# A change to a kernel

A Trainium2 kernel in raw Bass. Each change is traced through the code before it is run; then its result is given, and at the end why.

## The inputs

From the reference program:

~~~python
D_MODEL = 1024
BATCH = 1
SEQ = 512
DEPTH = 2
N_MIXERS = 2
N_POOL_GROUPS = 4
POOL_GROUP = D_MODEL // N_POOL_GROUPS
POOL_WINDOWS = (2, 4, 8, 16)
N_HEADS = 16
QK_NOPE = 64
QK_ROPE = 32
V_HEAD = 64
Q_LORA = D_MODEL // 4
KV_LORA = D_MODEL // 8
ROPE_THETA = 10000.0
D_FF = 11 * D_MODEL // 4
Q_BLOCK = 128
EPS = 1e-6
N_MOD = 9
N_POOL_LAYERS = (DEPTH + 1) // 2
N_MLA_LAYERS = DEPTH // 2
ATTN_SCALE = (QK_NOPE + QK_ROPE) ** -0.5
HEAD_DIM = 64
SB_HEADS = 8
SB_WIDTH = SB_HEADS * HEAD_DIM
NSA_HEADS = 8
NSA_KV_HEADS = 2
NSA_GROUP = NSA_HEADS // NSA_KV_HEADS
NSA_WIDTH = NSA_HEADS * HEAD_DIM
NSA_KV_WIDTH = NSA_KV_HEADS * HEAD_DIM
NSA_BRANCHES = 3
CMP_LEN = 32
CMP_STRIDE = 16
CMP_HIDDEN = 256
SEL_BLOCK = 64
SEL_TOP_N = 8
WINDOW = 512
NORM_EPS = 1e-6
FORCED_BONUS = 1e4
NEG_INF = -1e30
N_IN = 4 * SB_WIDTH + NSA_WIDTH + 6 * NSA_KV_WIDTH + NSA_BRANCHES * NSA_HEADS + NSA_WIDTH + 2 * D_MODEL
_drawn_inputs = setup_inputs
def setup_inputs(seed=0):
    out = dict(first_inputs(seed))
    for name, value in second_inputs(seed + 1).items():
        if name != "x":
            out[name + "_2"] = value
    return out
def setup_inputs(seed=0):
    import zlib
    import numpy as np
    out = dict(_drawn_inputs(seed))
    spreads = {}
    factors = {'pool_b': 3.956,
     'mla_q_norm': 6.183,
     'norm_g_2': 8.0,
     'q_norm_g_2': 8.0,
     'k_norm_g_2': 8.0,
     'cmp_pe_2': 8.0,
     'cmp_b1_2': 8.0}
    for name, (base, spread) in spreads.items():
        noise = np.random.default_rng([zlib.crc32(name.encode()), seed]).standard_normal(out[name].shape)
        drawn = base * np.exp(spread * noise) if base else spread * noise
        out[name] = __import__('jax').numpy.asarray(drawn.astype(out[name].dtype))
    for name, factor in factors.items():
        out[name] = (out[name] * factor).astype(out[name].dtype)
    return out
~~~

## The kernel

This version passes the check below. Parts that the changes do not touch are left out, as marked.

~~~python
from contextlib import ExitStack
import numpy as np
import concourse.bass as bass
from concourse import mybir
ALU = mybir.AluOpType
ACT = mybir.ActivationFunctionType
AXX = mybir.AxisListType.X
F32 = mybir.dt.float32
F32R = mybir.dt.float32r
I32 = mybir.dt.int32
P = 128
D = 1024
S = 512
NC = D // P
# ... lines 15 to 17 left out
RAW, RING, LEAD = 2, 4, 2
# ... lines 19 to 26 left out
class Signal:
    def __init__(self, sem):
        self.sem, self.values, self.planned, self.given = sem, {}, 0, 0
    def plan(self, *labels):
        for label in labels:
            assert label not in self.values, label
            self.planned += 1
            self.values[label] = self.planned
    def plan_loop(self, label, total):
        self.values[label] = self.planned
        self.planned += total
    def at(self, label):
        return self.values[label]
    def give(self, instruction, label):
        self.given += 1
        assert self.values[label] == self.given, (label, self.values[label], self.given)
        instruction.then_inc(self.sem, 1)
    def give_loop(self, label, total):
        assert self.values[label] == self.given, label
        self.given += total
class Chain:
    def __init__(self, engine, sem):
        self.engine, self.sem, self.n = engine, sem, 0
# ... lines 50 to 57 left out
class Columns:
    def __init__(self):
        self.at, self.n = {}, 0
    def add(self, name, n):
        self.at[name] = self.n
        self.n += n
def param_columns():
    c = Columns()
    for name, n in (("c", 8), ("ada_b", 144), ("norm_g", 96), ("pool_b", 8), ("pool_scale", 8),
                    ("q_norm", 2), ("kv_norm", 1), ("norm_g_2", 16), ("q_norm_2", 2),
                    ("k_norm_2", 6), ("cmp_b1", 8), ("cmp_pe", 64)):
        c.add(name, n)
# ... lines 70 to 73 left out
def kernel_program(nc, stream, ada, xT, params, consts, constsr, pool_band, mla_rope, rope_cst,
                   pos, w2, out, NU):
    col = param_columns()
    with ExitStack() as ctx:
        top = [(nc.sbuf_base + 63) // 64 * 64]
        def at(name, shape, dt=F32):
            size = 4 * int(np.prod(shape[1:]))
            made = nc.alloc_sbuf_tensor_at(name, shape, dt, offset=top[0])
            top[0] += (size + 31) // 32 * 32
            return made
# ... lines 84 to 88 left out
        sq = at("sq", [P, 2, S])
        std = at("std", [P, S])
        rstd = at("rstd", [P, S])
        ta_base = top[0]
        ta = at("ta", [P, 2, S])
        tb = at("tb", [P, 2, S])
# ... lines 95 to 119 left out
        ada_raw = at("ada_raw", [P, 2, D])
        ada_acc = at("ada_acc", [P, D])
        top[0] = region
        y_pool = at("y_pool", [P, NC, S])
        z_hi = at("z_hi", [P, 4, D], F32R)
        z_lo = at("z_lo", [P, 4, D], F32R)
        band = at("band", [P, 3, 4, BAND])
# ... lines 127 to 132 stand in the diff
        raw_loaded = [sem("raw_loaded%d" % i) for i in range(RAW)]
        ada_loaded = [sem("ada_loaded%d" % i) for i in range(2)]
        small_loaded = sem("small_loaded")
        x_loaded = sem("x_loaded")
        first_loaded = [sem("first_loaded%d" % i) for i in range(4)]
        stage_loaded = sem("stage_loaded")
        hi_ready, lo_ready = sem("hi_ready"), sem("lo_ready")
        ada_used, ada_sum, mod_ready = sem("ada_used"), sem("ada_sum"), sem("mod_ready")
        preloaded = sem("preloaded")
        stored = sem("stored")
        act_own, dve_own = sem("act_own"), sem("dve_own")
        prod = Signal(sem("products"))
        evac = Signal(sem("evacuated"))
        evac_hi = Signal(sem("evacuated_hi"))
        sq_ready = Signal(sem("squares"))
# ... lines 148 to 153 stand in the diff
        std_ready = Signal(sem("std_ready"))
        rstd_ready = Signal(sem("rstd_ready"))
        x_ready = Signal(sem("x_ready"))
        scaled = Signal(sem("scaled"))
        part_hi = Signal(sem("part_hi"))
        h_ready = Signal(sem("h_ready"))
        value = Signal(sem("values"))
# ... lines 161 to 172 left out
        def plan_norm(L, n):
            for c in range(n):
                sq_ready.plan((L, c))
                sums.plan((L, c))
# ... lines 177 to 181 left out
        def plan_pre(L):
            if L in FULL:
                for c in range(NC):
                    sq_ready.plan((L, "pre", c))
                    sums.plan((L, "pre", c))
                for signal in (roots, inverses, spread):
                    signal.plan((L, "pre"))
            for c in range(NC):
                scaled.plan((L, c))
                part_hi.plan((L, c))
                h_ready.plan((L, c))
        def plan_post(L):
            F = (L, "post")
# ... lines 195 to 201 stand in the diff
                for signal in (roots, inverses, spread):
                    signal.plan((F, which))
            for c in range(NC):
                x_ready.plan((L, c))
        def plan_ffn(L):
            own[L, "u"], own[L, "g"] = cur.u, cur.g
            plan_pre(L)
# ... lines 209 to 272 left out
        def split_lo_gpsimd(pool):
            first = own["by_gpsimd"]
# ... lines 275 to 278 left out
            pool.wait_ge(lo_ready, first)
            rounds = (NU - first) // RING
            with pool.Fori(0, rounds) as i:
                for k in range(RING):
                    one(i, first + k)
            for u in range(first + rounds * RING, NU):
                one(None, u)
        def three_passes(pe, dst, weights, moving, first=True, last=True, skip=False):
            n, total = 0, 3 * len(weights)
            for wi, mi in ((0, 0), (1, 0), (0, 1)):
                for w, m in zip(weights, moving):
                    mm = pe.matmul(dst, w[wi], m[mi], start=(first and n == 0),
# ... lines 291 to 301 left out
        def dense_first(pe, L, u, g, units, lag=4):
            for k in range(NC + lag):
                if k < NC:
                    pe.wait_ge(h_ready.sem, h_ready.at((L, k)))
                for m in range(units):
# ... lines 307 to 312 left out
                    mm = three_passes(pe, bank(g + m), unit_blocks(u + m, [c]), chunks_of(h_hi, h_lo, [c]),
                                      first=(c == 0), last=(c == NC - 1))
# ... lines 315 to 328 left out
        def norm_act(act, L, sources, n_of, width=S):
            for c, (src, wait) in enumerate(sources):
                if wait:
                    act.wait_ge(*wait)
                if c >= 2:
                    act.wait_ge(sums.sem, sums.at((L, c - 2)))
                v = sq_ready.at((L, c))
                sq_ready.give(act.activation(sq[:, v % 2, :width], src, ACT.Square), (L, c))
            act.wait_ge(sums.sem, sums.at((L, len(sources) - 1)))
            root_act(act, L, n_of, width)
        def root_act(act, L, n_of, width=S):
            if own[L, "before"] is not None:
                act.wait_ge(rstd_ready.sem, rstd_ready.at(own[L, "before"]))
            std_ready.give(act.activation(std[:, :width], psum[:, 7, :width], ACT.Sqrt,
                                          scale=1.0 / n_of, bias=eps[:, 0:1]), L)
        def norm_pe(pe, L, n, matrix, width=S):
            if own[L, "before"] is not None:
                pe.wait_ge(std_ready.sem, std_ready.at(own[L, "before"]))
            for c in range(n):
                v = sq_ready.at((L, c))
                pe.wait_ge(sq_ready.sem, v)
                sums.give(pe.matmul(psum[:, 7, :width], matrix, sq[:, v % 2, :width],
                                    start=(c == 0), stop=(c == n - 1)), (L, c))
        def norm_dve(dve, L, width=S):
            dve.wait_ge(std_ready.sem, std_ready.at(L))
            rstd_ready.give(dve.reciprocal(rstd[:, :width], std[:, :width]), L)
            dve.wait_ge(rstd_ready.sem, rstd_ready.at(L))
        def column_sums(pe, squares, b, column, first=False):
            for t in range(4):
                mm = pe.matmul(psum[:, b, column + t:column + t + 1], squares[:, t * P:(t + 1) * P], ones[:, 0:1],
                               start=(first and t == 0), stop=True, skip_group_check=True)
            return mm
# ... lines 361 to 366 left out
        def full_act(act, L, sources):
            for c, (src, wait) in enumerate(sources):
                if wait:
                    act.wait_ge(*wait)
                if c >= 2:
                    act.wait_ge(sums.sem, sums.at((L, "pre", c - 2)))
                sq_ready.give(act.activation(sq[:, c % 2], src, ACT.Square, scale=1.0 / 32), (L, "pre", c))
            act.wait_ge(sums.sem, sums.at((L, "pre", NC - 1)))
            roots.give(act.activation(stat[:, 3], psum[:, 4, 0:4], ACT.Sqrt, bias=eps[:, 0:1]), (L, "pre"))
        def full_pe(pe, L):
            for c in range(NC):
                pe.wait_ge(sq_ready.sem, sq_ready.at((L, "pre", c)))
                sums.give(column_sums(pe, sq[:, c % 2], 4, 0, first=(c == 0)), (L, "pre", c))
# ... lines 380 to 386 left out
        def pre_act(act, L, shift=None):
            for c in range(NC):
                act.wait_ge(scaled.sem, scaled.at((L, c)))
                if shift is None:
                    op = act.activation(h_hi[:, c], tb[:, c % 2], ACT.Copy)
                else:
                    op = act.activation(h_hi[:, c], tb[:, c % 2], ACT.Identity, bias=mod[:, shift, c:c + 1])
                part_hi.give(op, (L, c))
        def scale_dve(dve, L, c, columns):
            if c >= 2:
                dve.wait_ge(h_ready.sem, h_ready.at((L, c - 2)))
            scaled.give(dve.scalar_tensor_tensor(out=tb[:, c % 2], in0=X[:, c], scalar=columns[:, c:c + 1],
                                                 in1=psum[:, 5], op0=ALU.mult, op1=ALU.mult), (L, c))
        def low_dve(dve, L, c, shift):
            dve.wait_ge(part_hi.sem, part_hi.at((L, c)))
            if shift is None:
                op = dve.tensor_tensor(h_lo[:, c], tb[:, c % 2], h_hi[:, c].bitcast(F32), ALU.subtract)
            else:
                op = dve.scalar_tensor_tensor(out=h_lo[:, c], in0=tb[:, c % 2], scalar=mod[:, shift, c:c + 1],
                                              in1=h_hi[:, c].bitcast(F32), op0=ALU.add, op1=ALU.subtract)
            h_ready.give(op, (L, c))
        def column_dve(dve, own_order, to, gains, index, weight=1.0):
            dve.wait_ge(mod_ready, index + 1)
            own_order.step(dve.scalar_tensor_tensor(out=to[:], in0=mod[:, index], scalar=1.0, in1=gains,
                                                    op0=ALU.add, op1=ALU.mult))
            if weight != 1.0:
                own_order.step(dve.tensor_scalar(to[:], to[:], weight, None, ALU.mult))
        def pre_dve(dve, L, columns, shift=None):
            dve.wait_ge(spread.sem, spread.at((L, "pre")))
            scale_dve(dve, L, 0, columns)
            for c in range(NC):
                if c + 1 < NC:
                    scale_dve(dve, L, c + 1, columns)
                low_dve(dve, L, c, shift)
        def post_chunk_act(act, L, n, g, y, scale=1.0 / 32, bias=0.0):
# ... lines 422 to 435 stand in the diff
                sq_ready.give_loop(F, 2 * NC)
        def post_chunk_dve(dve, own_order, L, n, g, y):
            F = (L, "post")
            before = gathered.at(F)
            dve.wait_ge(prod.sem, prod.at(("g", g + n)))
            if L == "pool":
                b = col.at["pool_b"] + n
                op = dve.tensor_scalar(y[:, n], bank(g + n), par[:, b:b + 1], pool_col[:, 0, n:n + 1],
                                       ALU.add, ALU.mult)
# ... lines 445 to 448 left out
            if n:
                dve.wait_ge(gathered.sem, before + n)
            product = dve.scalar_tensor_tensor(out=rstd[:] if n == 0 else tb[:, 1], in0=X[:, n], scalar=2.0 / D,
                                               in1=y[:, n], op0=ALU.mult, op1=ALU.mult)
            if n == 0 or n == NC - 1:
                product.then_inc(gathered.sem, 1)
            else:
                own_order.step(product)
                added = dve.tensor_tensor(rstd[:], rstd[:], tb[:, 1], ALU.add)
                if L != "pool":
                    own_order.link(added)
                    dve.wait_ge(sq_ready.sem, sq_ready.at(F) + 2 * n + 2)
                    own_order.link(dve.tensor_tensor(std[:], std[:], sq[:, 0], ALU.add))
                    added = dve.tensor_tensor(tb[:, 0], tb[:, 0], sq[:, 1], ALU.add)
                added.then_inc(gathered.sem, 1)
            if n == NC - 1:
                gathered.give_loop(F, NC)
# ... lines 466 to 481 stand in the diff
            column_sums(pe, tb[:, 1], 7, 4)
            pe.wait_ge(sq_ready.sem, squares + 2 * NC)
# ... lines 484 to 495 stand in the diff
            roots.give(act.activation(stat[:, 1], psum[:, 4, 0:4], ACT.Sqrt, bias=eps[:, 0:1]), (F, "r"))
            if ahead is not None:
                split_hi(act, ahead)
            act.wait_ge(means.sem, means.at(F))
            roots.give(act.activation(stat[:, 3], stat[:, 0], ACT.Sqrt, bias=eps[:, 0:1]), (F, "s"))
            if ahead is not None:
                split_hi(act, ahead + 1)
        def post_dve(dve, own_order, L, y, after, columns, shift, ahead):
            F = (L, "post")
            dve.wait_ge(roots.sem, roots.at((F, "r")))
            inverses.give(dve.reciprocal(stat[:, 2], stat[:, 1]), (F, "r"))
            dve.wait_ge(inverses.sem, inverses.at((F, "r")))
            dve.wait_ge(sums.sem, sums.at((F, "z")))
            t = stat[:, 4]
            own_order.step(dve.tensor_tensor(t, stat[:, 2], psum[:, 7, 8:12], ALU.mult))
            own_order.step(dve.tensor_tensor(t, t, psum[:, 7, 4:8], ALU.add))
            own_order.step(dve.tensor_tensor(t, t, stat[:, 2], ALU.mult))
            own_order.step(dve.tensor_tensor(t, t, stat[:, 0], ALU.add))
            means.give(dve.tensor_scalar(stat[:, 0], t, 0.0, None, ALU.max), F)
            dve.wait_ge(roots.sem, roots.at((F, "s")))
            inverses.give(dve.reciprocal(stat[:, 5], stat[:, 3]), (F, "s"))
            dve.wait_ge(spread.sem, spread.at((F, "r")))
            moved = {}
            def move(c):
                own_order.link(dve.tensor_tensor(ta[:, c % 2], y[:, c], psum[:, 6], ALU.mult))
                moved[c] = own_order.n
            move(0)
            for c in range(NC):
# ... lines 524 to 528 left out
                x_ready.give(dve.tensor_tensor(X[:, c], X[:, c], ta[:, c % 2], ALU.add), (L, c))
                if c == 0:
                    dve.wait_ge(spread.sem, spread.at((F, "s")))
# ... lines 532 to 538 left out
        def ada_rows(dve, j, i, ks):
            for k in ks:
                t = NC * j + k
                if i is None:
                    if t % 4 == 0:
                        dve.wait_ge(first_loaded[t // 4], 16)
                    if t:
                        dve.wait_ge(ada_used, t)
                    src = ada_first[:, t]
                else:
                    dve.wait_ge(ada_loaded[k % 2], i * 64 + 16 * ((t - 2 * NC) // 2 + 1))
                    dve.wait_ge(ada_used, i * NC + t)
                    src = ada_raw[:, k % 2]
                if k == 0:
                    op = dve.tensor_scalar(ada_acc[:], src, silu_c[:, 0:1], None, ALU.mult)
                else:
                    op = dve.scalar_tensor_tensor(out=ada_acc[:], in0=src, scalar=silu_c[:, k:k + 1],
                                                  in1=ada_acc[:], op0=ALU.mult, op1=ALU.add)
                op.then_inc(ada_used, 1)
        def ada_close_pe(pe, j, i):
            if i is None:
                pe.wait_ge(ada_used, NC * j + NC)
                if j:
                    pe.wait_ge(mod_ready, j)
            else:
                pe.wait_ge(ada_used, i * NC + (NC * j + NC))
# ... lines 565 to 569 left out
        def ada_close_dve(dve, j, i):
            b = col.at["ada_b"]
            if i is None:
                dve.wait_ge(ada_sum, j + 1)
                dve.tensor_tensor(mod[:, j], psum[:, 6, 0:NC], par[:, b + NC * j:b + NC * (j + 1)],
                                  ALU.add).then_inc(mod_ready, 1)
            else:
                dve.wait_ge(ada_sum, i + (j + 1))
                dve.tensor_tensor(mod[:, bass.ds(i + j, 1), :].rearrange("p a n -> p (a n)"),
                                  psum[:, 6, 0:NC], par[:, bass.ds(i * NC + (b + NC * j), NC)],
                                  ALU.add).then_inc(mod_ready, 1)
# ... lines 581 to 605 left out
        def ffn_pe(pe, L, segments, j2):
# ... lines 607 to 618 left out
            for times, j in segments:
                with pe.Fori(0, times) as i:
# ... lines 621 to 631 left out
            for i in range(2):
                for n in range(4):
                    for m in range(3):
                        ks = range(8 * m, min(8 * m + 8, NF))
                        pe.wait_ge(lo_ready, i * 12 + (u1 + 3 * n + m + 1))
                        if m == 0:
                            pe.wait_ge(evac.sem, i * 4 + (g1 + n - 4 + 1))
                            if i:
                                pe.wait_ge(sq_ready.sem, sq_ready.at((L, "post")) + 2 * n + 1)
                        if i == 0 and n == 0 and m == 2:
                            pe.wait_ge(evac.sem, evac.at(("g", g1 - 1)))
                        three_passes(pe, bank(g1 + n), unit_blocks(u1 + 3 * n + m, range(len(ks))),
                                     chunks_of(a_hi, a_lo, ks), first=(m == 0),
# ... lines 645 to 649 left out
        def ffn_act(act, L, shift, segments):
# ... lines 651 to 658 left out
            def pair(i, q):
# ... lines 660 to 669 left out
                act.activation(ta[:, s], bank(g0 + 2 * q), ACT.Silu).then_inc(value.sem, 1)
                act.wait_ge(evac.sem, step(8, g0 + 2 * q + 1))
                dst = a_hi[:, q] if i is None else a_hi[:, bass.ds(i * 4 + q, 1), :].rearrange("p a n -> p (a n)")
                act.activation(dst, tb[:, s], ACT.Copy).then_inc(part_hi.sem, 1)
# ... lines 674 to 676 left out
            for times, j in segments:
                with act.Fori(0, times) as i:
# ... lines 679 to 692 left out
        def ffn_dve(dve, own_order, L, gains, mods, segments, j2):
# ... lines 694 to 701 left out
            def pair(i, q, j, rows):
# ... lines 703 to 715 left out
                dve.tensor_tensor(tb[:, s], ta[:, s], bank(g0 + 2 * q + 1), ALU.mult).then_inc(evac.sem, 1)
                dve.wait_ge(part_hi.sem, step(4, p0 + q + 1))
                f = slice(q, q + 1) if i is None else bass.ds(i * 4 + q, 1)
                dve.tensor_tensor(a_lo[:, f, :].rearrange("p a n -> p (a n)"), tb[:, s],
# ... lines 720 to 724 left out
            for times, j in segments:
                with dve.Fori(0, times) as i:
# ... lines 727 to 744 left out
        def pool_pe(pe, L):
            u, g = own[L, "u"], own[L, "g"]
            for group in range(4):
# ... lines 748 to 753 left out
                for t in range(4):
# ... lines 755 to 757 left out
                    mm = three_passes(pe, bank(g + 4 * pair + t)[:, 256 * half:256 * half + 256],
                                      [(h_hi[:, 2 * group + k, tok], h_lo[:, 2 * group + k, tok]) for k in range(2)],
                                      ws, first=(half == 0), last=(half == 1), skip=True)
# ... lines 761 to 764 left out
            for c in range(NC):
                free_bank(pe, g + c)
                if c >= 4:
                    pe.wait_ge(sq_ready.sem, sq_ready.at((L, "post")) + 2 * (c - 4) + 1)
                pe.wait_ge(evac.sem, evac.at(("g", own[L, "g"] + 4 * (c // 4) + 3)))
                feat = slice(c * P, (c + 1) * P)
                for t in range(4):
                    q0, q1 = max(0, t * P - EDGE), min(S, (t + 1) * P + EDGE)
                    kind = (0, 1, 1, 2)[t]
                    b0 = q0 - t * P + EDGE
                    for z in (z_hi, z_lo):
                        mm = pe.matmul(bank(g + c)[:, q0:q1], z[:, t, feat],
                                       band_hi[:, kind, c // 2, b0:b0 + q1 - q0],
                                       start=(t == 0 and z is z_hi), stop=(t == 3 and z is z_lo),
                                       skip_group_check=True)
                    if t in (0, 3):
                        edge = slice(0, EDGE) if t == 0 else slice(S - EDGE, S)
# ... lines 782 to 789 stand in the diff
            act.dma_start(band[:], pool_band).then_inc(stage_loaded, 16)
            pre_act(act, L, 3)
            act.wait_ge(stage_loaded, 16)
            part_hi.give(act.activation(band_hi[:], band[:], ACT.Copy), (L, "band"))
            u, g = own[L, "u"], own[L, "g"]
            split_hi(act, u + 2)
            for n in range(8):
# ... lines 797 to 868 left out
        def values_pe(pe, L, A, t, passes):
            g, first, final, dst = A["group"](t)
            if 0 in passes:
                pe.wait_ge(turned_lo.sem, turned_lo.at((L, 4 * t + 3)))
                if first:
# ... lines 874 to 876 left out
            for n_pass in passes:
                wi, mi = ((0, 0), (1, 0), (0, 1))[n_pass]
                for j in range(n):
                    q, count = A["start"](t, j), n * n_pass + j
                    mm = pe.matmul(dst[:, q:S], A["values"](t, j)[wi],
                                   A["moving"](mi, t, rows, j), start=(first and count == 0),
# ... lines 883 to 953 left out
        scores = Signal(sem("scores"))
        peak = Signal(sem("peaks"))
        probs = Signal(sem("probabilities"))
        probs_scaled = Signal(sem("probabilities_scaled"))
        turned = Signal(sem("turned"))
        turned_hi = Signal(sem("turned_hi"))
        turned_lo = Signal(sem("turned_lo"))
# ... lines 961 to 994 left out
        def plan_mla(L):
# ... lines 996 to 1013 left out
            sums.plan((L, "rot", "k"))
# ... lines 1015 to 1024 left out
            for c in range(4):
                for signal in (sums, scaled, part_hi, h_ready):
# ... lines 1027 to 1082 left out
        mla_attention = {
            "tasks": HEADS, "width": lambda t, i: S, "scores": mla_scores,
            "gate": lambda t, i: None, "p": ta, "slots": 2,
# ... lines 1086 to 1098 left out
        def mla_extra(L):
            def product(pe, kind, p):
# ... lines 1101 to 1108 left out
                else:
                    for j in range(4):
                        tok = slice(j * P, (j + 1) * P)
                        mm = three_passes(pe, bank(g)[:, tok], [(kv_hi[:, tok], kv_lo[:, tok])],
                                          unit_blocks(u, [p]), first=(j == 0), last=(j == 3), skip=True)
# ... lines 1114 to 1183 left out
        def rotary(r):
            return ta[:, r] if r < 2 else turned_q[:, r - 2]
        def mla_pe(pe, L):
# ... lines 1187 to 1192 left out
            sums.give(pe.matmul(psum[:, 5], mconst[:], lat[:, 3], start=True, stop=True), (L, "rot", "k"))
# ... lines 1194 to 1201 left out
            for r in range(4):
                pe.wait_ge(evac.sem, evac.at(("g", g + r)))
                pe.wait_ge(scaled.sem, scaled.at((L, "rot", r - 1 if r else "k")))
                sums.give(pe.matmul(psum[:, 5], mconst[:], rotary(r), start=True, stop=True),
# ... lines 1206 to 1210 left out
            for n in range(NC):
                pe.wait_ge(lo_ready, u + n + 1)
                free_bank(pe, g + n)
                if n >= 4:
                    pe.wait_ge(sq_ready.sem, sq_ready.at((L, "post")) + 2 * (n - 4) + 1)
# ... lines 1216 to 1225 left out
        def mla_act(act, order, L):
# ... lines 1227 to 1233 left out
            for c in range(2):
                split_value_act(act, (L, "cq", c), ta[:, c], cq_hi[:, c])
            split_value_act(act, (L, "kv"), tb[:, 0], kv_hi[:])
            act.wait_ge(scaled.sem, scaled.at((L, "rot", "k")))
            for rows, first in ((slice(64, 96), 0), (slice(32, 64), 1)):
                op = act.activation(kt_hi[rows, first:4:2], tb[rows, 1:2].broadcast_to((32, 2, S)), ACT.Copy)
# ... lines 1240 to 1243 left out
            for r in range(4):
                split_value_act(act, (L, "rot", r), tb[:, r % 2], qr_hi[:, r])
# ... lines 1246 to 1256 left out
        def rotate_dve(dve, order, label, src, cos, sin, swapped, dst):
            order.step(dve.tensor_tensor(dst, src, cos, ALU.mult))
            dve.wait_ge(sums.sem, sums.at(label))
            order.step(dve.tensor_tensor(std[:, :dst.shape[1]], swapped, sin, ALU.mult))
            scaled.give(dve.tensor_tensor(dst, dst, std[:, :dst.shape[1]], ALU.add), label)
        def mla_dve(dve, order, L):
# ... lines 1263 to 1274 left out
            for c in range(2):
                scaled.give(dve.scalar_tensor_tensor(out=ta[:, c], in0=lat[:, c], scalar=par[:, qn + c:qn + c + 1],
                                                     in1=rstd[:], op0=ALU.mult, op1=ALU.mult), (L, "cq", c))
            for c in range(2):
                split_value_dve(dve, (L, "cq", c), ta[:, c], cq_hi[:, c], cq_lo[:, c])
            dve.wait_ge(h_ready.sem, h_ready.at((L, "cq", 1)))
            norm_dve(dve, (L, "nkv"))
            scaled.give(dve.scalar_tensor_tensor(out=tb[:, 0], in0=lat[:, 2], scalar=par[:, kn:kn + 1],
                                                 in1=rstd[:], op0=ALU.mult, op1=ALU.mult), (L, "kv"))
            split_value_dve(dve, (L, "kv"), tb[:, 0], kv_hi[:], kv_lo[:])
            dve.wait_ge(stage_loaded, own[L, "loaded"])
            rotate_dve(dve, order, (L, "rot", "k"), lat[:, 3], mrope[:, 0], mrope[:, 1], psum[:, 5], tb[:, 1])
            dve.wait_ge(part_hi.sem, part_hi.at((L, "rot", "k")))
            for rows, first in ((slice(64, 96), 0), (slice(32, 64), 1)):
                op = dve.tensor_tensor(kt_lo[rows, first:4:2], tb[rows, 1:2].broadcast_to((32, 2, S)),
# ... lines 1290 to 1381 left out
        zs = Signal(sem("sb_scores"))
        logs = Signal(sem("sb_logs"))
        softplus = Signal(sem("sb_softplus"))
        exponent = Signal(sem("sb_exponents"))
        weights = Signal(sem("sb_weights"))
        weights_lo = Signal(sem("sb_weights_split"))
        gated = Signal(sem("merge_gates"))
        filled = Signal(sem("merge_products"))
        MERGE = []
# ... lines 1391 to 1544 left out
        def natural_pe(pe, u, g, per_unit, width, units_of):
            for t in range(4):
                free_bank(pe, g + t)
            for m in range(units_of):
# ... lines 1549 to 1551 left out
                for t in range(4):
                    tok = slice(t * P, (t + 1) * P)
                    mm = three_passes(
# ... lines 1555 to 1557 left out
                        first=(m == 0), last=(m == units_of - 1))
# ... lines 1559 to 1574 left out
        def sb_pe(pe, L):
            def z(m):
# ... lines 1577 to 1584 left out
                for j, q, b, at_ in sb_blocks(L, m):
                    keys = slice(j * P, (j + 1) * P)
                    three_passes(pe, psum[:, b, at_:at_ + S - j * P],
                                 [(ka_hi[rows, h // 2, keys], ka_lo[rows, h // 2, keys])],
                                 [(ya_hi[rows, h // 2, q], ya_lo[rows, h // 2, q])],
                                 first=(at_ == 0), last=False, skip=True)
# ... lines 1591 to 1751 left out
        def free_merge_bank(pe, L, f):
            if f >= 2:
                done = filled if MERGE[f - 2][0] == "a" else gated
                pe.wait_ge(done.sem, done.at((L, f - 2)))
# ... lines 1756 to 1772 left out
        def merge_act(act, L, k):
            for f in merge_ends(k - 1):
# ... lines 1775 to 1778 left out
                if kind == "ga":
                    if i >= 2:
                        act.wait_ge(filled.sem, filled.at((L, MERGE.index(("a", i - 2, unit - i % 2 - 1)))))
                    dst = sq[:, i % 2]
# ... lines 1783 to 1788 left out
        def merge_dve(dve, L, k):
            for f in merge_ends(k - 1):
                kind, i, unit = MERGE[f]
                if kind == "a":
                    dve.wait_ge(prod.sem, prod.at(("f", L, f)))
                    dve.wait_ge(gated.sem, gated.at((L, MERGE.index(("ga", i, unit - 2 + i % 2)))))
                    filled.give(dve.scalar_tensor_tensor(out=merged_a(i), in0=sq[:, i % 2], scalar=1.0,
                                                         in1=merge_bank(f), op0=ALU.add, op1=ALU.mult), (L, f))
        def nsa_extra(L):
            def run(eng, who, k, phase=0):
# ... lines 1799 to 1821 left out
                if who == "act":
                    eng.wait_ge(evac.sem, evac.at(("g", g)))
                    part_hi.give(eng.activation(nq_hi[:, c], rstd[:], ACT.Copy), (L, "yb", c))
                    return
                for s in steps:
                    if s == 0:
# ... lines 1828 to 1831 left out
                        evac.give(eng.tensor_tensor(rstd[:], sparse_out(c), zb[:, c], ALU.mult), ("g", g))
                    else:
                        eng.wait_ge(part_hi.sem, part_hi.at((L, "yb", c)))
                        h_ready.give(eng.tensor_tensor(nq_lo[:, c], rstd[:], nq_hi[:, c].bitcast(F32),
# ... lines 1836 to 1848 left out
        def item_rotate_pe(pe, L, n):
# ... lines 1850 to 1853 left out
            sums.give(pe.matmul(psum[:, 4 + n % 2, 0:w], crf[:, 1], ta[:, n % 2, 0:w], start=True,
# ... lines 1855 to 1860 left out
        def item_hi_act(act, L, n):
            src, hi, _, w, _ = item(n)
            split_value_act(act, (L, "rot", n), tb[:, n % 2, 0:w], hi)
        def item_norm_dve(dve, l, n):
# ... lines 1865 to 1869 left out
            if n >= 2:
                dve.wait_ge(sums.sem, sums.at((L, "rot", n - 2)))
                dve.wait_ge(scaled.sem, scaled.at((L, "rot", n - 2)))
            scaled.give(dve.scalar_tensor_tensor(out=ta[:, n % 2, 0:w], in0=src, scalar=item_gain(l, n),
                                                 in1=rstd[:, 0:w], op0=ALU.mult, op1=ALU.mult),
                        (L, "xn", n))
        def item_rotate_dve(dve, order, L, n):
# ... lines 1877 to 1880 left out
            dst = tb[:, n % 2, 0:w]
            order.step(dve.tensor_tensor(dst, ta[:, n % 2, 0:w], rcos[:, off:off + w], ALU.mult))
            dve.wait_ge(sums.sem, sums.at((L, "rot", n)))
            order.step(dve.tensor_tensor(pn[:, 0, 0:w], psum[:, 4 + n % 2, 0:w], rsin[:, off:off + w],
                                         ALU.mult))
            scaled.give(dve.tensor_tensor(dst, dst, pn[:, 0, 0:w], ALU.add), (L, "rot", n))
            split_value_dve(dve, (L, "rot", n), dst, hi, lo)
        def hybrid_pe(pe, l):
# ... lines 1889 to 1914 left out
            for kv in range(2):
                pe.wait_ge(h_ready.sem, h_ready.at((L, "f", kv)))
                free_bank(pe, g)
                for m in range(4):
# ... lines 1919 to 1923 left out
                    mm = three_passes(pe, bank(g)[0:62, 0:256], fs, ws, first=(m == 0), last=(m == 3))
# ... lines 1925 to 1927 left out
                for half in range(2):
                    mm = pe.transpose(bank(g + 1)[:, 62 * half:62 * half + 62],
                                      tb[0:62, 0, P * half:P * half + P], ident[0:62, 0:62])
# ... lines 1931 to 1966 left out
            for k in range(NC):
                pe.wait_ge(h_ready.sem, h_ready.at((L, "mg", k)))
                mm = three_passes(pe, bank(g), unit_blocks(u, [k]), [(mg_hi[:, k], mg_lo(k))],
                                  first=(k == 0), last=(k == NC - 1))
# ... lines 1971 to 1979 left out
        def hybrid_act(act, order, l, before):
# ... lines 1981 to 2017 left out
            for k in range(2):
                act.wait_ge(scaled.sem, scaled.at((L, "angle", k)))
                value.give(act.activation((rsin, rcos)[k][:], flat((tb, sq)[k], TAB), ACT.Sin), (L, "trig", k))
# ... lines 2021 to 2042 left out
            for kv in range(2):
                split_value_act(act, (L, "f", kv), flat(ta, 992), f_hi[:])
# ... lines 2045 to 2064 left out
            for n in range(NC):
                if n % 2 == 0:
                    split_hi(act, u + n // 2 + LEAD)
                split_value_act(act, (L, "mg", n), sq[:, n % 2], mg_hi[:, n], 0.5)
# ... lines 2069 to 2072 left out
        def tables_dve(dve, order, L):
            a, t = flat(ta, TAB), flat(pn, TAB)
            dve.wait_ge(stage_loaded, own[L, "loaded1"])
            order.step(dve.tensor_copy(a[:, 0:S], posi[:]))
            order.step(dve.tensor_reduce(t[:, 0:32], a[:, 0:S].rearrange("p (a b) -> p a b", b=16), AXX, ALU.add))
            order.link(dve.tensor_scalar(a[:, S + 31:S + 32], t[:, 31:32], 1.0 / 32, None, ALU.mult))
            order.step(dve.tensor_tensor(a[:, S:S + 31], t[:, 0:31], t[:, 1:32], ALU.add))
# ... lines 2080 to 2086 left out
            for k in range(2):
                r = flat((tb, sq)[k], TAB)
                order.step(dve.tensor_scalar(t, a, 1 / two_pi, 0.25 * k, ALU.mult, ALU.add))
                order.step(dve.tensor_scalar(t, t, magic, None, ALU.add))
                order.step(dve.tensor_scalar(t, t, magic, None, ALU.subtract))
                order.step(dve.scalar_tensor_tensor(out=r, in0=t, scalar=-c1, in1=a, op0=ALU.mult, op1=ALU.add))
                order.step(dve.scalar_tensor_tensor(out=r, in0=t, scalar=-c2, in1=r, op0=ALU.mult, op1=ALU.add))
                order.step(dve.scalar_tensor_tensor(out=r, in0=t, scalar=-c3, in1=r, op0=ALU.mult, op1=ALU.add))
                if k:
                    order.step(dve.tensor_scalar(r, r, two_pi / 4, None, ALU.add))
# ... lines 2097 to 2099 left out
        def hybrid_dve(dve, order, l):
# ... lines 2101 to 2174 left out
            for kv in range(2):
                pe_col = col.at["cmp_pe"] + 32 * l + 16 * kv
                dve.wait_ge(h_ready.sem, h_ready.at((L, "rot", 6 if kv else 5)))
                if kv == 0:
                    dve.wait_ge(sums.sem, sums.at((L, "rot", 5)))
                else:
                    dve.wait_ge(prod.sem, prod.at(("g", g - 1)))
                for side in range(2):
                    for a in range(2):
                        blocks_of = zk[:, kv, side].rearrange("p (j b) -> p b j", b=8)[:, :, a:a + 31]
                        dst = flat(ta, 992).rearrange("p (q s j) -> p q s j", q=16, s=2)[:, 8 * a:8 * a + 8, side]
                        op = dve.tensor_tensor(dst, blocks_of,
                                               par[:, pe_col + 8 * a:pe_col + 8 * a + 8].unsqueeze(2).broadcast_to((P, 8, 31)),
                                               ALU.add)
# ... lines 2189 to 2193 left out
                split_value_dve(dve, (L, "f", kv), flat(ta, 992), f_hi[:], f_lo[:])
# ... lines 2195 to 2197 left out
                evac.give(dve.tensor_copy(tb[0:62, 0, 0:256], bank(g)[0:62, 0:256]), ("g", g))
# ... lines 2199 to 2216 left out
            def merge_lo(n):
                dve.wait_ge(part_hi.sem, part_hi.at((L, "mg", n)))
                h_ready.give(dve.scalar_tensor_tensor(out=mg_lo(n), in0=sq[:, n % 2], scalar=0.5,
                                                      in1=mg_hi[:, n].bitcast(F32), op0=ALU.mult,
                                                      op1=ALU.subtract), (L, "mg", n))
            for n in range(NC):
# ... lines 2223 to 2225 left out
                m = sq[:, n % 2]
                evac.give(dve.scalar_tensor_tensor(out=m, in0=gate_b[:, n], scalar=1.0, in1=bank(g + n),
                                                   op0=ALU.add, op1=ALU.mult), ("g", g + n))
# ... lines 2229 to 2231 left out
                scaled.give(dve.tensor_tensor(m, m, merged_a(n), ALU.add), (L, "mg", n))
            merge_lo(NC - 1)
            u, g = own[L, "ud"], own[L, "gd"]
            for n in range(NC):
                split_lo(dve, u + n + LEAD)
                dve.wait_ge(prod.sem, prod.at(("g", g + n)))
                evac.give(dve.tensor_tensor(X[:, n], X[:, n], bank(g + n), ALU.add), ("g", g + n))
# ... lines 2239 to 2254 left out
        def _(sp):
# ... lines 2256 to 2258 left out
            rows = [ada[4 * k:4 * k + 4].rearrange("t p n -> p t n") for k in range(4)]
# ... lines 2260 to 2263 left out
            with sp.Fori(0, (NU - RAW) // RAW) as i:
                for k in range(RAW):
                    sp.wait_ge(lo_ready, i * RAW + (k + 1))
                    sp.dma_start(raw[:, k], stream[bass.ds(i * RAW + (k + RAW), 1)]
# ... lines 2268 to 2273 left out
                sp.dma_start(out[:, c], X[:, c]).then_inc(stored, 16)
            sp.wait_ge(stored, 16 * NC)
        @block.gpsimd
        def _(pool):
            for k in (1, 2):
                pool.dma_start(ada_first[:, 4 * k:4 * k + 4], ada[4 * k:4 * k + 4]
                               .rearrange("t p n -> p t n")).then_inc(first_loaded[k], 16)
# ... lines 2281 to 2292 stand in the diff
            pe.wait_ge(small_loaded, 48)
            ffn_pe(pe, "ffn0", with_ada["ffn0"], down_ada["ffn0"])
            pool_pe(pe, "pool")
            ffn_pe(pe, "ffn1", with_ada["ffn1"], down_ada["ffn1"])
            ffn_pe(pe, "ffn2", with_ada["ffn2"], down_ada["ffn2"])
            mla_pe(pe, "mla")
            ffn_pe(pe, "ffn3", with_ada["ffn3"], down_ada["ffn3"])
# ... lines 2300 to 2385 left out
def constants():
# ... lines 2387 to 2406 left out
    for g, w in enumerate((2, 4, 8, 16)):
        first, end = np.maximum(pos - w // 2, 0), np.minimum(pos + w // 2, S)
        inside = (pos[:, None] >= first[None, :]) & (pos[:, None] < end[None, :])
        mean = np.where(inside, (1.0 / (end - first)).astype(f)[None, :], f(0))
# ... lines 2411 to 2424 left out
def kernel(x, c, ada_w, ada_b, norm_g, ffn_w_in, ffn_w_out, pool_w, pool_b, pool_scale, mla_w_in,
# ... lines 2426 to 2442 left out
    def ffn_units(layer, sub):
        w_in, w_out = a_(ffn_w_in)[layer, sub], a_(ffn_w_out)[layer, sub]
        gate, up = blocks(w_in[:, :FF]), blocks(w_in[:, FF:])
        first = units(np.stack([gate, up], 1))
        down = blocks(w_out)
        second = np.concatenate([units(down[n]) for n in range(NC)])
        return [first, second]
# ... lines 2450 to 2465 left out
    ada = a_(ada_w).reshape(2, NC, P, 9, D).transpose(0, 3, 1, 2, 4).reshape(144, P, D)
    xT = a_(x)[0].T.reshape(NC, P, S).transpose(1, 0, 2)
    tables = constants()
    inputs = {"stream": stream, "ada": ada, "xT": xT, "params": params}
# ... lines 2470 to 2484 left out
~~~

## The check

Each version is built for the chip and then run in the instruction-level simulator with its race detector on. The run must end, and the outputs must be finite and agree with the reference within bounds. A version can fail by a data race, a semaphore race, a deadlock, NaN or inf, wrong values, a read of memory that it has not written, or a refusal by the build. The simulator fills memory that was never written with NaN and refuses most reads of bytes that still belong to an earlier tile.

## Change 1, to the kernel above

~~~diff
--- before.py
+++ after.py
@@ -127,6 +127,7 @@
         band_hi = at("band_hi", [P, 3, 4, BAND], F32R)
         band_lo = at("band_lo", [P, 2, 4, EDGE], F32R)
         pool_col = at("pool_col", [P, 3, NC])
+        sq_odd = at("sq_odd", [P, 2, S])
         psum = ctx.enter_context(nc.psum_tensor("psum", [P, 8, S], F32))
         def sem(name):
             return ctx.enter_context(nc.semaphore(name))
@@ -148,6 +149,7 @@
         sums = Signal(sem("sums"))
         gathered = Signal(sem("gathered"))
         means = Signal(sem("mean_squares"))
+        squares_added = Signal(sem("squares_added"))
         roots = Signal(sem("roots"))
         inverses = Signal(sem("inverse_roots"))
         spread = Signal(sem("spread"))
@@ -195,7 +197,7 @@
             sq_ready.plan_loop(F, 2 * NC)
             gathered.plan_loop(F, NC)
             if L == "pool":
-                sums.plan(*[(F, n) for n in range(NC - 1)])
+                squares_added.plan(*[(F, n) for n in range(1, NC - 1)])
             sums.plan((F, "y"), (F, "z"))
             means.plan(F)
             for which in ("r", "s"):
@@ -422,14 +424,15 @@
             F = (L, "post")
             act.wait_ge(evac.sem, evac.at(("g", g + n)))
             if L == "pool":
-                if n >= 2:
-                    act.wait_ge(sums.sem, sums.at((F, n - 2)))
-                to_y, to_z = [(sq, ta)[n % 2][:, k] for k in range(2)]
+                tile = (sq, sq_odd)[n % 2]
+                if 3 <= n < NC - 1:
+                    act.wait_ge(squares_added.sem, squares_added.at((F, n - 2)))
             else:
+                tile = sq
                 if 2 <= n < NC - 1:
                     act.wait_ge(gathered.sem, gathered.at(F) + n)
-                to_y, to_z = ((std[:], tb[:, 0]) if n == 0 else (ta[:, 0], ta[:, 1]) if n == NC - 1
-                              else (sq[:, 0], sq[:, 1]))
+            to_y, to_z = ((std[:], tb[:, 0]) if n == 0 else (ta[:, 0], ta[:, 1]) if n == NC - 1
+                          else (tile[:, 0], tile[:, 1]))
             act.activation(to_y, bank(g + n), ACT.Square, scale=scale, bias=bias).then_inc(sq_ready.sem, 1)
             act.activation(to_z, y[:, n], ACT.Square, scale=1.0 / 32).then_inc(sq_ready.sem, 1)
             if n == NC - 1:
@@ -466,16 +469,13 @@
         def post_pe(pe, L):
             F = (L, "post")
             squares, chunks = sq_ready.at(F), gathered.at(F)
+            last_y, last_z = ta[:, 0], ta[:, 1]
+            pe.wait_ge(gathered.sem, chunks + NC - 1)
             if L == "pool":
-                last_y, last_z = ta[:, 0], ta[:, 1]
-                pe.wait_ge(gathered.sem, chunks + NC - 1)
-                column_sums(pe, rstd[:], 7, 4)
-            else:
-                last_y, last_z = ta[:, 0], ta[:, 1]
-                pe.wait_ge(gathered.sem, chunks + NC - 1)
-                column_sums(pe, std[:], 4, 0, first=True)
-                column_sums(pe, rstd[:], 7, 4, first=True)
-                column_sums(pe, tb[:, 0], 7, 8)
+                pe.wait_ge(squares_added.sem, squares_added.at((F, NC - 2)))
+            column_sums(pe, std[:], 4, 0, first=True)
+            column_sums(pe, rstd[:], 7, 4, first=True)
+            column_sums(pe, tb[:, 0], 7, 8)
             pe.wait_ge(sq_ready.sem, squares + 2 * NC - 1)
             sums.give(column_sums(pe, last_y, 4, 0), (F, "y"))
             pe.wait_ge(gathered.sem, chunks + NC)
@@ -484,12 +484,16 @@
             sums.give(column_sums(pe, last_z, 7, 8), (F, "z"))
             spread_pe(pe, (F, "r"), 2, 6)
             spread_pe(pe, (F, "s"), 5, 5)
-        def post_chunk_pe(pe, L, n):
+        def add_squares_gpsimd(pool, L):
             F = (L, "post")
-            pe.wait_ge(sq_ready.sem, sq_ready.at(F) + 2 * n + 2)
-            tile = (sq, ta)[n % 2]
-            column_sums(pe, tile[:, 0], 4, 0, first=(n == 0))
-            sums.give(column_sums(pe, tile[:, 1], 7, 8, first=(n == 0)), (F, n))
+            for n in range(1, NC - 1):
+                tile = (sq, sq_odd)[n % 2]
+                if n > 1:
+                    pool.wait_ge(squares_added.sem, squares_added.at((F, n - 1)))
+                pool.wait_ge(sq_ready.sem, sq_ready.at(F) + 2 * n + 1)
+                pool.tensor_tensor(std[:], std[:], tile[:, 0], ALU.add)
+                pool.wait_ge(sq_ready.sem, sq_ready.at(F) + 2 * n + 2)
+                squares_added.give(pool.tensor_tensor(tb[:, 0], tb[:, 0], tile[:, 1], ALU.add), (F, n))
         def post_act(act, L, ahead):
             F = (L, "post")
             act.wait_ge(sums.sem, sums.at((F, "y")))
@@ -782,8 +786,6 @@
                         mm = pe.matmul(bank(g + c)[:, edge], z_hi[:, t, feat], band_lo[:, t // 3, c // 2],
                                        start=False, stop=(t == 3), skip_group_check=True)
                 prod.give(mm, ("g", g + c))
-                if c:
-                    post_chunk_pe(pe, L, c - 1)
             post_pe(pe, L)
         def pool_act(act, L, before):
             act.wait_ge(x_ready.sem, x_ready.at((before, 0)))
@@ -2281,12 +2283,15 @@
             first = 2 * NC
             for k in range(2):
                 pool.dma_start(ada_raw[:, k], ada[first + k]).then_inc(ada_loaded[k], 16)
-            pieces = 18 * NC
-            with pool.Fori(0, (pieces - first - 2) // 2) as i:
-                for k in range(2):
-                    pool.wait_ge(ada_used, i * 2 + (first + k + 1))
-                    pool.dma_start(ada_raw[:, k], ada[bass.ds(i * 2 + (first + k + 2), 1)]
-                                   .rearrange("a p n -> p (a n)")).then_inc(ada_loaded[k], 16)
+            def ada_pieces(done, rounds):
+                with pool.Fori(0, rounds) as i:
+                    for k in range(2):
+                        pool.wait_ge(ada_used, i * 2 + (done + k + 1))
+                        pool.dma_start(ada_raw[:, k], ada[bass.ds(i * 2 + (done + k + 2), 1)]
+                                       .rearrange("a p n -> p (a n)")).then_inc(ada_loaded[k], 16)
+            ada_pieces(first, 7 * NC // 2)
+            add_squares_gpsimd(pool, "pool")
+            ada_pieces(first + 7 * NC, 18 * NC // 2 - first // 2 - 7 * NC // 2 - 1)
             split_lo_gpsimd(pool)
         @block.tensor
         def _(pe):
~~~

### Trace

1. Hunks in order.
 - `sq_odd` [P,2,S], 4096 bytes per partition, goes after `pool_col` in the pool overlay.
 - New signal `squares_added`.
 - The plan drops `sums` labels (F,0..6) and adds `squares_added` labels (F,1..6).
 - `post_chunk_act`: in pool, chunk 0 goes to `std`/`tb[:,0]`, chunks 1..6 alternate `sq_odd`/`sq`, chunk 7 goes to `ta`.
 - `post_pe`: pool now sums `std`, `rstd`, `tb[:,0]` into banks 4 and 7.
 - `post_chunk_pe` is replaced by `add_squares_gpsimd`, and its call is removed.
 - The GpSimd ada loop is split in two around the additions.

2. Labels. `squares_added.plan` covers `range(1, NC - 1)`, so 1..6 get values 1..6. `give` runs n=1..6 in that order, so its assertion holds. The (F,n) labels of `sums` vanish from the plan, from PE's `give` and from ACT's wait together. `sums` then goes straight to (F,"y"), (F,"z"), in the order `post_pe` gives them. No printed line still asks for (F,n).

3. ACT trips, with B = `sq_ready.at(F)`.
 - n=0: writes `std` (B+1) and `tb[:,0]` (B+2).
 - n=1: `sq_odd`, no wait. n=2: `sq`, no wait.
 - n=3: `sq_odd` again, waits `squares_added` 1, which chunk 1's second addition gives.
 - n=4 waits 2, n=5 waits 3, n=6 waits 4.
 - n=7: `ta`, no wait.
 Can n=2 overwrite `sq` while PE still reads the pre-norm squares? `full_act` waited for `sums.at((L, "pre", NC - 1))` on ACT itself, so those reads are finished.
 Can n=0 overwrite a live `tb[:,0]`? The last pre-phase readers are `pre_act` on ACT and `low_dve` on DVE. ACT waits `evac.at(("g", g + n))`, given by DVE after its pre work, and PE needed every `h_ready` to form z. This closes.
 `std` was last read by PE in ffn0's post phase, before (F,"y"), which ACT awaited in `post_act`.

4. GpSimd trips.
 - n=1: waits B+3, `std += sq_odd[:,0]`; waits B+4, `tb[:,0] += sq_odd[:,1]`, gives 1. B+3 comes from ACT after B+1 and B+2, and the Trainium skill describes ScalarE as strict FIFO, so the seeds in `std` and `tb[:,0]` are in place.
 - n=2: waits `squares_added` 1, then B+5 and B+6, using `sq`.
 - n=6: waits 5, B+13, B+14, gives 6.
 Is the `std` addition, which has no increment, complete when the `tb` addition increments? The Trainium skill's GPSIMD page says each core starts N+1 only after its share of N, and that an instruction completes when all eight cores are done with writes landed. Completion of the `tb` addition therefore covers the `std` addition. Each addition also reads and writes the same partitions, so each core meets only its own data, and a semaphore wait stands between rounds besides.

5. Legality on GpSimd. Operands `std`, `tb`, `sq`, `sq_odd` are F32 SBUF tiles [P,S], with no PSUM operand. Sharing the port with DVE costs time only. Both inputs start at partition 0, so the different-quadrant hang does not arise.

6. DVE alongside. In pool, DVE writes `rstd` at n=0, then `tb[:,1]` and `rstd` for n=1..6, and `tb[:,1]` at n=7. It does not touch `tb[:,0]` or `std`, because `if L != "pool"` guards those additions. Disjoint bytes.

7. PE. `post_pe` waits `gathered` +7, which covers `rstd` through n=6, and `squares_added` 6, which covers `std` and `tb[:,0]`. Then `column_sums(std,4,0,first=True)` clears bank 4's bits; t=1..3 overwrite where the bits are clear. `rstd` with `first=True` clears bank 7 and fills columns 4..7; `tb[:,0]` then overwrites columns 8..11 on clear bits. Chunk 7 accumulates: `ta[:,0]` after B+15, `tb[:,1]` after `gathered` +8, `ta[:,1]` after B+16. Each of the eight chunks is counted once in every sum: seed, six additions, last.
 Did the removed block carry a wait that protected anything else? The product loop keeps `free_bank` and the `sq_ready ... + 2 * (c - 4) + 1` wait for bank reuse. The removed waits protected only `sq`/`ta` reads and bank sums that are also gone.

8. Later reuse. DVE reaches ffn1's `tb` and ACT its `sq` only after (F,"y")/(F,"z"), which PE gives after waiting `squares_added` 6. GpSimd's reads of `sq`, `sq_odd` and `tb[:,0]` are therefore ordered before any overwrite, including ffn1's writes over the overlay.

9. Ada counts. Old: pieces 144, first 16, (144-16-2)/2 = 63 rounds. New: 7*8//2 = 28 rounds, then 72-8-28-1 = 35, total 63. First loop's last trip, i=27, k=1: waits `ada_used` 54+18 = 72, loads piece 54+19 = 73. Second loop, `done`=72: first trip waits 73, loads 74; last trip i=34, k=1 waits 68+74 = 142, loads 143. Sequence and parity of `ada_raw[:,k]` are unchanged.

10. Can the split deadlock? GpSimd reaches the additions only after `ada_used` 72, and piece 74 is loaded only after them. That needs ffn0 to consume exactly pieces 16..71, seven rows, or at least 72 and no more than 74 pieces in total. The segment tables are left out. Printed evidence: `a_hi` is indexed `i * 4 + q`, and FF/128 = 22, so the looped pairs give five full iterations and two pairs remain; the down product runs `for i in range(2)` with a `j2` for ada. Five plus two rows is seven, ending at 2+7 = 9 rows = 72 pieces. The pool engine programs printed have no `ada_rows` call. The number fits, so ffn0 finishes without piece 74, and ffn1 can wait for it until the additions end. ACT at pool n=3 waits for GpSimd, which waits only for ACT's earlier squares: no cycle.

11. Does `sq_odd` land on the prefetched pieces 72, 73 in `ada_raw`, live throughout pool? `region` and the tiles before `ada_raw` are left out. ffn0 holds `a_hi` and `a_lo` while ada runs, 22*2048 = 45056 bytes each. If both stand in the region before `ada_raw`, it starts at +90112. `y_pool`, `z_hi`, `z_lo` take 49152; the bands, at an assumed edge of 8, about 14 KiB; `sq_odd` would end near 67.4 KB, below it. The layout is unseen, so this remains a risk without a printed fault.

12. Weighing. No printed line yields a fault. The riskiest new access is GpSimd's in-place update of `std`/`tb[:,0]` that PE then reads; `pe.wait_ge(squares_added.sem, squares_added.at((F, NC - 2)))` closes it. The remaining doubts are the seven-row count and the overlay position, and both fit the visible numbers. The forecast is a pass.

Verdict before the run: it passes the check (chance of passing: 83 in 100).

### Result

The version passed the check. It also gave the right result on a Trainium2 chip.

## Why change 1 passed

A near version failed with a data race:

~~~text
RaceCondition: Single-core race (core 0)
READ(std_54) without proper synchronization with prior op WRITE(std_54) which is Pool instruction #66, but this READ is only synchronized with Pool instructions through #4.
Prior Instruction I-246 :  PL TensorTensor wait:S[squares]>=27 out=[dt.float32@std_54_set:[[512, 128], [1, 512]]] in=[dt.float32@std_54_set:[[512, 128], [1, 512]], dt.float32@sq_odd_86_set:[[1024, 128], [1, 512]]] op=AluOpType.add 
Current Instruction I-250 :  PL TensorTensor wait:S[squares]>=29 out=[dt.float32@std_54_set:[[512, 128], [1, 512]]] in=[dt.float32@std_54_set:[[512, 128], [1, 512]], dt.float32@sq_53_set:[[1024, 128], [1, 512]]] op=AluOpType.add 
~~~

From that version to this one:

~~~diff
--- before.py
+++ after.py
@@ -489,4 +489,6 @@
             for n in range(1, NC - 1):
                 tile = (sq, sq_odd)[n % 2]
+                if n > 1:
+                    pool.wait_ge(squares_added.sem, squares_added.at((F, n - 1)))
                 pool.wait_ge(sq_ready.sem, sq_ready.at(F) + 2 * n + 1)
                 pool.tensor_tensor(std[:], std[:], tile[:, 0], ALU.add)
~~~

The fragile place is the GpSimd running sum. From n=2 on, each round reads and rewrites `std` and `tb[:, 0]`, which the previous Pool round wrote. ACT's `squares` counts are given for ACT's own tiles and do not wait for the previous round, so they do not order its Pool writes.

The line that keeps this right is `pool.wait_ge(squares_added.sem, squares_added.at((F, n - 1)))`. Round n-1 gives that value on its `tb[:, 0]` addition, which follows its `std` addition in Pool order.

The near version differs only by that guarded wait. Its message names I-246, waiting `squares>=27` and adding `sq_odd`, and I-250, waiting `squares>=29` and adding `sq`. With B = 24 these are B+3 and B+5, the `std` additions of n=1 and n=2. The read was "only synchronized with Pool instructions through #4", while the write was #66.

The rule comes from the message: for the race detector, consecutive Pool instructions need a completion wait or an explicit drain between them when one reads what the other wrote. The GPSIMD page requires such a wait where a different core wrote the partitions. Here both operands start at partition 0, so each core meets its own data. Whether the near version would go wrong on a chip is not run and unclear. This version was right on the chip.

Downstream, PE waits for `squares_added.at((F, NC - 2))`, value 6, before it reads either sum.

The trace in hindsight. The forecast was right.

Step 4 decided it, since it walks n=2 through the wait on `squares_added` 1. It then rests mainly on each core meeting its own data and adds the wait as standing there "besides"; the near run shows the checker requires it. Step 12 names PE's final wait as the closing line of the riskiest access, which covers PE's read but not the Pool-to-Pool one.

Steps 10 and 11 rested on left-out lines: the seven ada rows in ffn0, the overlay layout and an assumed edge of 8. The pass settles that the split did not hang and that `sq_odd` caused no detected overlap or wrong value. The recount of step 9 holds: 28 + 35 = 63 rounds, with 73 the last piece loaded before the additions and 143 the last of all.

To carry over. When an in-place accumulation moves to GpSimd, check that each round is ordered after the completion of its own previous round, by a wait or an explicit drain, because waits on the producer of the other operand do not order the accumulator for the race detector where that producer does not itself wait for the previous round.
